# A change to a kernel

A Trainium2 kernel in Tile for eight cores. Each change is traced through the code before it is run; then its result is given, and at the end why.

## The inputs

From the reference program:

~~~python
D_MODEL = 1024
BATCH = 1
SEQ = 1024
DEPTH = 1
CHUNK = 64
MEM_TOKENS = 256
SSM_WIDTH = D_MODEL // 2
SSM_GROUP_CH = 16
SSM_GROUPS = SSM_WIDTH // SSM_GROUP_CH
SSM_STATE = 64
FOX_WIDTH = D_MODEL - SSM_WIDTH
FOX_HEAD_DIM = 64
FOX_HEADS = FOX_WIDTH // FOX_HEAD_DIM
Q_BLOCK = 128
IN_PROJ_COLS = SSM_WIDTH + 3 * FOX_WIDTH + FOX_HEADS
XA_HEADS = 4
XA_HEAD_DIM = D_MODEL // XA_HEADS
FFN_HIDDEN = int(math.ceil(8 * D_MODEL / 3 / 256) * 256)
RMS_EPS = 1e-6
NEG_INF = -1e30
DT_MIN = 1e-3
DT_MAX = 1e-1
kernel_name = "hybrid_s5_fox_memxattn_block"
~~~

The reference program's inputs, by name, type and shape, before any split over the cores:

~~~text
x: bfloat16 [1, 1024, 1024]
mem: bfloat16 [1, 256, 1024]
mix_pre_g: bfloat16 [1024]
w_in: bfloat16 [1024, 2056]
ssm_a_re: bfloat16 [32, 64]
ssm_a_im: bfloat16 [32, 64]
ssm_log_dt: bfloat16 [32]
ssm_b_re: bfloat16 [32, 64, 16]
ssm_b_im: bfloat16 [32, 64, 16]
ssm_c_re: bfloat16 [32, 16, 64]
ssm_c_im: bfloat16 [32, 16, 64]
ssm_d: bfloat16 [512]
ssm_glu_w: bfloat16 [512, 512]
ssm_glu_b: bfloat16 [512]
fox_f_bias: bfloat16 [8]
ssm_out_g: bfloat16 [512]
fox_out_g: bfloat16 [512]
w_out: bfloat16 [1024, 1024]
mix_post_g: bfloat16 [1024]
xa_pre_g: bfloat16 [1024]
mem_g: bfloat16 [1024]
xa_wq: bfloat16 [1024, 1024]
xa_wkv: bfloat16 [1024, 2048]
xa_wo: bfloat16 [1024, 1024]
xa_post_g: bfloat16 [1024]
ffn_pre_g: bfloat16 [1024]
w_gate: bfloat16 [1024, 2816]
w_up: bfloat16 [1024, 2816]
w_down: bfloat16 [2816, 1024]
ffn_post_g: bfloat16 [1024]
~~~

## The kernel

This version passes the check below. Parts that the changes do not touch are left out, as marked.

~~~python
import math
from contextlib import ExitStack
import concourse.bass as bass
import concourse.tile as tile
from concourse import mybir
BF = mybir.dt.bfloat16
FH = mybir.dt.float16
F32 = mybir.dt.float32
ALU = mybir.AluOpType
ACT = mybir.ActivationFunctionType
AX = mybir.AxisListType
P = 128
TWO_PI = 6.2831845
MAGIC = 12582912.0
# ... lines 15 to 34 left out
def bc(ap, axis, n):
    u = ap.unsqueeze(axis)
    shape = list(u.shape)
    shape[axis] = n
    return u.broadcast_to(shape)
# ... lines 40 to 43 left out
def _body(tc, ins, outs):
    nc = tc.nc
    V, S, G, T, Y = nc.vector, nc.scalar, nc.gpsimd, nc.tensor, nc.sync
# ... lines 47 to 49 left out
    with ctx:
        per = ctx.enter_context(tc.sbuf_pool(name="per", bufs=1))
        ps = ctx.enter_context(tc.psum_pool(name="ps", bufs=1))
        def bank(shape, dt=F32, name="bk"):
            return ps.tile(shape, dt, name=name, tag="s", bufs=3)
        def mbank(shape, dt=F32, name="mb"):
            return ps.tile(shape, dt, name=name, tag="m", bufs=1)
        def wide(shape, dt=F32, name="wd"):
            return ps.tile(shape, dt, name=name, tag="w", bufs=2)
        pidS = S.partition_id()
        pidY = Y.partition_id()
        ident = per.tile([P, P], BF, name="ident")
        idh = per.tile([P, P], FH, name="idh")
# ... lines 63 to 65 left out
        glw = per.tile([64, 8, 512], BF, name="glw", tag="glw")
        mn_all = per.tile([P, 8, 2048], FH, name="mn_all", tag="mnall")
        gt = per.tile([64, 8, P], FH, name="gt")
        fx = per.tile([P, 8, 64], FH, name="fx")
# ... lines 70 to 73 left out
        gains = per.tile([P, 32], F32, name="gains")
        gmem, gxa, gffn = gains[:, 0:8], gains[:, 8:16], gains[:, 16:24]
        gso, gfo = gains[:, 24:28], gains[:, 28:32]
        glb = per.tile([1, 512], BF, name="glb")
        ones = per.tile([P, P], BF, name="ones")
# ... lines 79 to 81 left out
        ea = early_stack.enter_context(tc.sbuf_pool(name="early", bufs=1))
        xp = early_stack.enter_context(tc.sbuf_pool(name="xp", bufs=1))
        wr = ea.tile([P, 8, 4, 64], BF, name="wr", tag="rot")
        wf = ea.tile([P, 8, 1], BF, name="wf")
        gmn = ea.tile([8, P], BF, name="gmn")
        gn = ea.tile([32, P], BF, name="gn")
# ... lines 88 to 94 left out
        for i in range(4):
            xq.append(xp.tile([P, 2, 1024], BF, name=f"x{i}", offset=i * 4096))
# ... lines 97 to 99 left out
        def load_w(b):
            S.dma_start(out=wr[:, :, b], in_=win[:, :, bass.ds(pidS * 64 + b * 512, 64)])
        def rstd_of(dst, ssq, n, eps):
            w = ssq.shape[1]
            tmp = per.tile([P, w], F32, name="ms", tag="ms", bufs=4)
            G.tensor_scalar(out=tmp[:], in0=ssq, scalar1=1.0 / n, scalar2=eps,
                            op0=ALU.mult, op1=ALU.add)
            G.tensor_tensor(out=dst, in0=tmp[:], in1=mhalf[:, 0:w], op=ALU.pow)
        def rstd_of2(dst, sa, sb, eps):
            tmp = per.tile([P, 1], F32, name="ms1", tag="ms", bufs=4)
            G.tensor_scalar(out=tmp[:], in0=sa, scalar1=sb, scalar2=eps,
                            op0=ALU.add, op1=ALU.add)
            G.tensor_tensor(out=dst, in0=tmp[:], in1=mhalf[:, 0:1], op=ALU.pow)
        def early(shape, dt, name, **kw):
            return ea.tile(shape, dt, name=name, **kw)
        def t2k(name):
            return ea.tile([P, 512], F32, name=name, tag="t2k", bufs=4)
        def frac_neg(dst, src, tmp):
            V.tensor_scalar(out=tmp, in0=src, scalar1=MAGIC, scalar2=None, op0=ALU.add)
            V.scalar_tensor_tensor(out=dst, in0=tmp, scalar=MAGIC, in1=src,
                                   op0=ALU.subtract, op1=ALU.subtract)
# ... lines 121 to 133 left out
        S.dma_start(out=wf[:], in_=win[:, :, bass.ds(pidS + 2048, 1)])
        xt = [xq[i // 2][:, i % 2] for i in range(8)]
        G.memset(ident[:], 0.0)
        G.affine_select(out=ident[:], in_=ident[:], compare_op=ALU.not_equal, fill=1.0,
                        base=0, pattern=[[-1, P]], channel_multiplier=1)
        G.dma_start(out=row[:], in_=ins["ssm_log_dt"][:].unsqueeze(0))
        G.dma_start(out=par[:, 0:4], in_=ins["ssm_a_re"].rearrange("g n -> n g"))
        G.dma_start(out=par[:, 4:8], in_=ins["ssm_a_im"].rearrange("g n -> n g"))
        G.dma_start(out=par[:, 8:72].rearrange("p (g j) -> p g j", g=4),
                    in_=ins["ssm_b_re"].rearrange("g n j -> n g j"))
        G.dma_start(out=par[:, 72:136].rearrange("p (g j) -> p g j", g=4),
                    in_=ins["ssm_b_im"].rearrange("g n j -> n g j"))
        G.dma_start(out=c_b[:, 0], in_=ins["ssm_c_re"].rearrange("g i n -> (g i) n"))
        G.dma_start(out=c_b[:, 1], in_=ins["ssm_c_im"].rearrange("g i n -> (g i) n"))
        for o, n, k in ((0, 8, "mem_g"), (8, 8, "xa_pre_g"), (16, 8, "ffn_pre_g"),
                        (24, 4, "ssm_out_g"), (28, 4, "fox_out_g")):
            Y.dma_start(out=gn[o:o + n], in_=ins[k].rearrange("(k p) -> k p", p=P))
# ... lines 151 to 153 left out
        rsx = early([P, 8], F32, "rsx")
        xT = xp.tile([P, 8, 1024], BF, name="xT", offset=16384)
        rB = early([P, 2, 512], F32, "rB")
        qa = early([69, 1024], FH, "qa")
        ka = early([69, 1024], FH, "ka")
        uT = early([P, 1024], FH, "uT")
        vN = early([P, 8, 65], FH, "vN")
# ... lines 161 to 163 left out
        sgn = early([P, 1], F32, "sgn")
# ... lines 165 to 168 left out
        hpi = early([P, 1], F32, "hpi")
        o8 = early([P, 8], F32, "o8")
        kc = early([P, 8, 5], FH, "kc")
        qc = early([P, 8, 5], FH, "qc")
        V.memset(ones[:], 1.0)
        V.memset(mhalf[:], -0.5)
        V.memset(vN[:, :, 64:65], 1.0)
        V.memset(sgn[0:64], 1.0)
        V.memset(sgn[64:128], -1.0)
        V.memset(dph[0:64], 0.0)
        V.memset(dph[64:128], 0.25)
        V.memset(hpi[:], TWO_PI / 4)
        V.memset(o8[:], 1.0)
        V.memset(kc[:, :, 0:2], 32.0)
        V.memset(qc[:, :, 2:5], 32.0)
        V.tensor_scalar(out=dph2[:], in0=dph[:], scalar1=0.25, scalar2=None, op0=ALU.add)
        V.tensor_scalar(out=scl[:], in0=sgn[:], scalar1=-TWO_PI, scalar2=None, op0=ALU.mult)
        V.tensor_scalar(out=scl2[:], in0=sgn[:], scalar1=TWO_PI, scalar2=None, op0=ALU.mult)
        V.tensor_copy(out=idh[:], in_=ident[:])
        V.tensor_copy(out=idf[:], in_=ident[:])
        V.tensor_copy(out=idd[:], in_=bc(ident[0:64, 0:64], 1, 2))
# ... lines 190 to 192 left out
        ch = early([P, P], F32, "ch")
        gp = early([P, 4, 16, 16], BF, "gp")
        cm2 = early([P, 4, 8, 16], BF, "cm2")
        ex = early([P, 4, 15, 16], BF, "ex")
        adiag = early([P, 8, 16], BF, "adiag")
        pin = early([P, 4, 15, 16], BF, "pin")
        pot = early([P, 8, 7, 16], BF, "pot")
        tri = early([P, P], F32, "tri")
        onf = early([P, P], F32, "onf")
        mq = early([P, P], BF, "mq")
        mk = early([P, P], BF, "mk")
        cdup = early([64, 2, 2, 64], BF, "cdup")
        G.iota(kk[:], pattern=[[1, 9]], base=0, channel_multiplier=0,
               allow_small_or_imprecise_dtypes=True)
        G.iota(ch[:], pattern=[[1, P]], base=0, channel_multiplier=0,
               allow_small_or_imprecise_dtypes=True)
        G.memset(gp[:, :, 0:7], 0.0)
        G.memset(ex[:], 0.0)
        for k in range(8):
            G.tensor_copy(out=adiag[:, 7 - k], in_=ident[:, k * 16:(k + 1) * 16])
# ... lines 213 to 241 left out
        wAh = early([P, 8, P], FH, "wAh")
        wBh = early([P, 8, 64], FH, "wBh")
        wVh = early([P, 8, 65], FH, "wVh")
        gmix = early([P, 8], F32, "gmix")
        def square_x(tt):
            sq = per.tile([P, 1024], BF, name="sq", tag="sqj", bufs=2)
            S.activation(out=sq[:], in_=xt[tt], func=ACT.Square, accum_out=ssx[:, tt:tt + 1])
        def xpose(tt):
            tp = bank([P, 8, P], BF, "tp")
            for k in range(8):
                T.transpose(out=tp[:, k], in_=xt[tt][:, k * 128:(k + 1) * 128], identity=ident[:])
            return tp
        def xevac(tt, tp):
            V.tensor_copy(out=xT[:, :, tt * 128:(tt + 1) * 128], in_=tp[:])
        pab = [wide([P, 2, 512], F32, "pab") for _ in range(2)]
        def passA(g):
            for k in range(8):
                T.matmul(out=pab[g][:, 0], lhsT=wAh[:, k], rhs=xT[:, k, g * 512:g * 512 + 512],
                         start=k == 0, stop=k == 7)
        def passB(g):
            for k in range(8):
                T.matmul(out=pab[g][0:64, 1], lhsT=wBh[:, k], rhs=xT[:, k, g * 512:g * 512 + 512],
                         start=k == 0, stop=k == 7)
        def passV(g):
            pv = bank([P, 4, 65], F32, "pv")
            for j in range(4):
                tt = 4 * g + j
                for k in range(8):
                    T.matmul(out=pv[:, j], lhsT=xT[:, k, tt * 128:(tt + 1) * 128],
                             rhs=wVh[:, k], start=k == 0, stop=k == 7)
            return pv
        def stats_x(g):
            gs = slice(4 * g, 4 * g + 4)
            rstd_of(rsx[:, gs], ssx[:, gs], 1024, EPS)
        def rows_x(g):
            rbp = bank([P, 512], F32, "rbp")
            for j in range(4):
                T.matmul(out=rbp[:, j * 128:(j + 1) * 128], lhsT=bc(rsx[:, 4 * g + j], 1, P),
                         rhs=idf[:], start=True, stop=True)
            S.copy(out=rB[:, g], in_=rbp[:])
        def evac_u(g):
            V.tensor_tensor(out=uT[64:128, g * 512:g * 512 + 512], in0=pab[g][64:128, 0],
                            in1=rB[64:128, g], op=ALU.mult)
        def evac_q(g):
            V.tensor_tensor(out=qa[0:64, g * 512:g * 512 + 512], in0=pab[g][0:64, 0],
                            in1=rB[0:64, g], op=ALU.mult)
        def evac_k(g):
            V.tensor_tensor(out=ka[0:64, g * 512:g * 512 + 512], in0=pab[g][0:64, 1],
                            in1=rB[0:64, g], op=ALU.mult)
        def evac_f(g, pv):
            gs = slice(4 * g, 4 * g + 4)
            V.tensor_tensor(out=fN[:, gs], in0=pv[:, :, 64], in1=rsx[:, gs], op=ALU.mult)
        def evac_v(g, pv):
# ... lines 295 to 300 stand in the diff
        xevac(1, tp1)
        for tt in range(4):
            square_x(tt)
        gps = mbank([P, 8], BF, "gps")
        T.transpose(out=gps[:], in_=gmn[:], identity=ident[0:8, 0:8])
# ... lines 306 to 311 stand in the diff
        V.tensor_tensor(out=wAh[:, :, 64:128], in0=wr[:, :, 0], in1=bc(gmix[:], 2, 64), op=ALU.mult)
        xevac(3, tp3)
        stats_x(0)
# ... lines 315 to 323 stand in the diff
                 start=True, stop=True)
        T.matmul(out=pp[:, 136:140], lhsT=ones[0:1], rhs=row[:], start=True, stop=True)
        prm = early([P, 140], F32, "prm")
        V.tensor_copy(out=prm[:], in_=pp[:])
        are, aim = prm[:, 0:4], prm[:, 4:8]
        bre = prm[:, 8:72].rearrange("p (g j) -> p g j", g=4)
        bim = prm[:, 72:136].rearrange("p (g j) -> p g j", g=4)
        ldt = prm[:, 136:140]
        dtt = early([P, 4], F32, "dtt")
        lam = early([P, 4], F32, "lam")
        th = early([P, 4], F32, "th")
        tmp4 = early([P, 4], F32, "tmp4")
        thn = early([P, 4], F32, "thn")
        ph8 = early([P, 4], F32, "ph8")
        phr = early([P, 4], F32, "phr")
        NA = 4 * 9
        arg = early([P, 2 * NA + 8], F32, "arg")
        argt = early([P, 2 * NA + 8], F32, "argt")
        sc = early([P, 2 * NA + 8], F32, "sc")
        rk = early([P, NA], F32, "rk")
        rk3 = rk[:].rearrange("p (g k) -> p g k", g=4)
# ... lines 345 to 408 stand in the diff
        abi = early([P, 4], F32, "abi")
# ... lines 410 to 431 stand in the diff
        bbi = early([P, 4, 16], F32, "bbi")
        u64 = early([P, 4, 16], F32, "u64")
        w64 = early([P, 4, 16], F32, "w64")
        V.tensor_tensor(out=bbi[:], in0=bc(fre[:], 2, 16), in1=bim, op=ALU.mult)
        V.tensor_tensor(out=w64[:], in0=bc(fim[:], 2, 16), in1=bre, op=ALU.mult)
        V.tensor_tensor(out=bbr[:], in0=bc(fre[:], 2, 16), in1=bre, op=ALU.mult)
# ... lines 438 to 443 stand in the diff
        hu4 = hu[:].rearrange("p (g k j) -> p g k j", g=4, k=8)
        hb = early([P, 4, P], BF, "hb")
        G.tensor_tensor(out=hu4, in0=bc(bbi[:], 2, 8), in1=bc(t2[:, :, 0:8], 3, 16), op=ALU.mult)
# ... lines 447 to 466 stand in the diff
            pf = pin[64:128, g].rearrange("p b j -> p (b j)")
            for k in range(8):
# ... lines 469 to 496 stand in the diff
            T.matmul(out=w0[:, g * 128:(g + 1) * 128], lhsT=bm[:, g, 0:128], rhs=us[:, g],
                     start=True, stop=True)
        for g in range(4):
            T.matmul(out=w1[:, g * 128:(g + 1) * 128], lhsT=bm[:, g, 64:192], rhs=us[:, g],
                     start=True, stop=True)
        V.tensor_tensor_scan(out=li[:], data0=o8[:], data1=lf[:], initial=0.0, op0=ALU.mult,
                             op1=ALU.add)
        V.tensor_sub(out=li[:], in0=li[:], in1=lf[:])
        G.memset(onf[:], 1.0)
# ... lines 506 to 534 stand in the diff
        G.tensor_scalar(out=cm2[:], in0=gc[:, :, 1:9], scalar1=scl[:, 0:1],
                        scalar2=1.0 / TWO_PI, op0=ALU.mult, op1=ALU.mult)
# ... lines 537 to 571 stand in the diff
        pts = {}
        def smax(qt):
            n = (qt + 1) * 128
            sm = wide([P, 1024], F32, "sm")
            for c0 in range(0, n, 512):
                cn = min(512, n - c0)
                last = c0 + cn == n
                T.matmul(out=sm[:, c0:c0 + cn], lhsT=qa[:, qt * 128:(qt + 1) * 128],
                         rhs=ka[:, c0:c0 + cn], start=True, stop=not last)
                if last:
                    T.matmul(out=sm[:, n - 128:n], lhsT=ident[:], rhs=mq[:], start=False,
                             stop=True)
            V.reduce_max(out=mx[:, qt:qt + 1], in_=sm[:, 0:n], axis=AX.X)
        def qrows(hf):
            hs = slice(4 * hf, 4 * hf + 4)
            V.tensor_scalar(out=qc[:, hs, 0], in0=mx[:, hs], scalar1=-1.0 / 32, scalar2=None, op0=ALU.mult)
            V.scalar_tensor_tensor(out=qc[:, hs, 1], in0=mx[:, hs], scalar=-1.0 / 32, in1=qc[:, hs, 0],
                                   op0=ALU.mult, op1=ALU.subtract)
            qp = bank([P, 512], F32, "qp")
            for j in range(4):
                T.matmul(out=qp[64:69, j * 128:(j + 1) * 128], lhsT=qc[:, 4 * hf + j],
                         rhs=idh[:], start=True, stop=True)
            S.copy(out=qa[64:69, hf * 512:hf * 512 + 512], in_=qp[64:69])
        def scores(hf, kt):
            q0 = max(kt * 128, hf * 512)
            n = hf * 512 + 512 - q0
            diag = kt * 128 >= hf * 512
            st = bank([P, 512], F32, "st")
            T.matmul(out=st[:, 0:n], lhsT=ka[:, kt * 128:(kt + 1) * 128],
                     rhs=qa[:, q0:q0 + n], start=True, stop=not diag)
            if diag:
                T.matmul(out=st[:, 0:128], lhsT=ident[:], rhs=mk[:], start=False, stop=True)
            pt = xp.tile([P, 512], FH, name=f"pt{hf}_{kt}", offset=16384 + 1024 * (4 * hf + kt))
            S.activation(out=pt[:, 512 - n:512], in_=st[:, 0:n], func=ACT.Exp)
            pts[hf, kt] = pt
        def values(hf):
            hs = slice(4 * hf, 4 * hf + 4)
            ov = bank([P, 4, 65], F32, "ov")
            for j in range(4):
                qt = 4 * hf + j
                for kt in range(qt + 1):
                    T.matmul(out=ov[:, j], lhsT=pts[hf, kt][:, j * 128:(j + 1) * 128],
                             rhs=vN[:, kt], start=kt == 0, stop=kt == qt)
            V.reciprocal(out=rs8[:, hs], in_=ov[:, :, 64])
            V.tensor_tensor(out=fsend[:, hs], in0=ov[:, :, 0:64], in1=bc(rs8[:, hs], 2, 64),
# ... lines 617 to 650 stand in the diff
        smax(5)
        smax(6)
        values(0)
        smax(7)
        qrows(1)
        for kt in range(8):
            scores(1, kt)
        values(1)
        cc.remote_dma_broadcast_einops(fx[:], fsend[:], remote_sem=sem_fx,
                                       rearrange="R p S c -> S p R c")
        ssm_ = early([P, 1], F32, "ssm_")
        rsm = early([P, 1], F32, "rsm")
        sq = per.tile([P, 1024], BF, name="sq", tag="sqj", bufs=2)
# ... lines 664 to 669 stand in the diff
        V.tensor_tensor(out=memT[:], in0=mtp[:], in1=bc(gmem, 2, P), op=ALU.mult)
        wqT = xp.tile([P, 2, 1024], FH, name="wqT", offset=0)
        for dt in range(2):
            wtp = bank([P, 8, P], BF, "wtp")
            for k in range(8):
                T.transpose(out=wtp[:, k], in_=wq[:, k, dt * 128:(dt + 1) * 128], identity=ident[:])
            S.copy(out=wqT[:, dt].rearrange("p (k q) -> p k q", k=8), in_=wtp[:])
        rbm = mbank([P, P], F32, "rbm")
        T.matmul(out=rbm[:], lhsT=bc(rsm[:, 0], 1, P), rhs=idf[:], start=True, stop=True)
        rBm = early([P, P], F32, "rBm")
        S.copy(out=rBm[:], in_=rbm[:])
        kvp = bank([P, 4, P], F32, "kvp")
        for i, w in enumerate((wk, wv)):
            for dt in range(2):
                for k in range(8):
                    T.matmul(out=kvp[:, 2 * i + dt], lhsT=w[:, k, dt * 128:(dt + 1) * 128],
                             rhs=memT[:, k], start=k == 0, stop=k == 7)
        kvT = xp.tile([P, 4, P], FH, name="kvT", offset=6144)
        V.tensor_tensor(out=kvT[:, 0:2], in0=kvp[:, 0:2], in1=bc(rBm[:], 1, 2), op=ALU.mult)
        S.copy(out=kvT[:, 2:4], in_=kvp[:, 2:4])
        mn = xp.tile([P, 2048], FH, name="mn", offset=8192)
        for hf in range(2):
            mp = bank([P, 4, P], F32, "mp")
            for j in range(4):
                k = 4 * hf + j
                for dt in range(2):
                    T.matmul(out=mp[:, j], lhsT=wqT[:, dt, k * 128:(k + 1) * 128],
                             rhs=kvT[:, dt], start=dt == 0, stop=dt == 1)
            V.tensor_tensor(out=mn[:, hf * 512:hf * 512 + 512].rearrange("p (k m) -> p k m", k=4),
                            in0=mp[:], in1=bc(gxa[:, 4 * hf:4 * hf + 4], 2, P), op=ALU.mult)
        for hf in range(2):
            np_ = bank([P, 512], F32, "np_")
            for dt in range(2):
                T.matmul(out=np_[:], lhsT=kvT[:, 2 + dt], rhs=wo[:, dt, hf * 512:hf * 512 + 512],
                         start=dt == 0, stop=dt == 1)
            S.activation(out=mn[:, 1024 + hf * 512:1536 + hf * 512], in_=np_[:], func=ACT.Copy,
                         scale=rsm[:, 0:1])
        cc.remote_dma_broadcast_einops(mn_all[:], mn[:], remote_sem=sem_mn, repeat="R p c -> S p R c")
        order.close()
        cc.wait_inc(sem_gt, 16, acquire=[gt[:]])
        cc.wait_inc(sem_fx, 16, acquire=[fx[:]])
        cc.wait_inc(sem_mn, 16, acquire=[mn_all[:]])
        coll.close()
        early_stack.close()
        ph = ctx.enter_context(tc.sbuf_pool(name="ph", bufs=1, reuse_waits="tile"))
        la = ctx.enter_context(tc.sbuf_pool(name="late", bufs=1, reuse_waits="tile"))
        off = 0
        for i, (c0, cn) in list(enumerate(HC))[1:]:
            for lst, src, nm in ((wgc, wgd, "wg"), (wuc, wud, "wu")):
                t = la.tile([P, 8, cn], BF, name=f"{nm}{i}", offset=off)
                off += 16 * cn
                Y.dma_start(out=t[:], in_=src[:, :, c0:c0 + cn])
                lst.append(t)
# ... lines 723 to 731 left out
        glp = bank([P, 512], F32, "glp")
        T.matmul(out=glp[:], lhsT=two[:], rhs=glb[:], start=True, stop=False)
        for r in range(8):
            T.matmul(out=glp[:], lhsT=gt[:, r], rhs=glw[:, r], start=False, stop=r == 7)
        gnp = bank([P, 512], F32, "gnp")
# ... lines 737 to 740 left out
        S.activation(out=sg[:], in_=glp[:], func=ACT.Tanh, scale=0.5)
        ys = ph.tile([P, 512], FH, name="ys")
        V.scalar_tensor_tensor(out=ys[:], in0=sg[:], scalar=1.0, in1=gnp[:], op0=ALU.add, op1=ALU.mult)
        fxf = fx[:].rearrange("p r c -> p (r c)")
        ftp = mbank([P, 4, P], FH, "ftp")
        for k in range(4):
            T.transpose(out=ftp[:, k], in_=fxf[:, k * 128:(k + 1) * 128], identity=idh[:])
        fT = ph.tile([P, 4, P], FH, name="fT")
        V.tensor_tensor(out=fT[:], in0=ftp[:], in1=bc(gfo, 2, P), op=ALU.mult)
        sq = per.tile([P, 1024], BF, name="sq", tag="sqj", bufs=2)
        S.activation(out=sq[:, 0:512], in_=fxf, func=ACT.Square, accum_out=st2[:, 1:2])
        rstd_of(rr2[:, 1:2], st2[:, 1:2], 512, EPS)
        pB = wide([P, 1024], F32, "pB")
        for hf in range(2):
# ... lines 755 to 757 left out
        ytp = bank([P, 4, P], FH, "ytp")
        for k in range(4):
            T.transpose(out=ytp[:, k], in_=ys[:, k * 128:(k + 1) * 128], identity=idh[:])
        ysT = ph.tile([P, 4, P], FH, name="ysT")
        V.tensor_tensor(out=ysT[:], in0=ytp[:], in1=bc(gso, 2, P), op=ALU.mult)
        sq = per.tile([P, 1024], BF, name="sq", tag="sqj", bufs=2)
        S.activation(out=sq[:, 0:512], in_=ys[:], func=ACT.Square, accum_out=st2[:, 0:1])
        rstd_of(rr2[:, 0:1], st2[:, 0:1], 512, 4 * EPS)
        zA = ph.tile([P, 1024], F32, name="zA")
        for hf in range(2):
            S.activation(out=zA[:, hf * 512:hf * 512 + 512], in_=pB[:, hf * 512:hf * 512 + 512],
                         func=ACT.Copy, scale=rr2[:, 1:2])
        pA = wide([P, 1024], F32, "pA")
        for hf in range(2):
# ... lines 772 to 777 left out
        def postnorm(zsrc, res, gpost, name, out_dt=FH):
            i = sidx[0]
            sidx[0] += 1
            zg = ph.tile([P, 1024], F32, name="zg", tag="zg", bufs=1)
            for hf in range(2):
                sl = slice(hf * 512, hf * 512 + 512)
                z = zsrc(hf)
                sq = per.tile([P, 1024], BF, name="sq", tag="sqj", bufs=2)
                S.activation(out=sq[:, 0:512], in_=z, func=ACT.Square, scale=1.0 / 32,
# ... lines 787 to 790 left out
            for hf in range(2):
                sl = slice(hf * 512, hf * 512 + 512)
                V.scalar_tensor_tensor(out=xn[:, sl], in0=zg[:, sl], scalar=rst[:, i:i + 1],
                                       in1=res[:, sl], op0=ALU.mult, op1=ALU.add)
            return xn
        def z1(hf):
            sl = slice(hf * 512, hf * 512 + 512)
            V.scalar_tensor_tensor(out=zA[:, sl], in0=pA[:, sl], scalar=rr2[:, 0:1], in1=zA[:, sl],
                                   op0=ALU.mult, op1=ALU.add)
            return zA[:, sl]
        x1 = postnorm(z1, xown, g_mpost, "x1")
        def pre_transpose(xn, gain, name):
            i = sidx[0]
            sidx[0] += 1
            hT = ph.tile([P, 8, P], FH, name=name, tag="hT", bufs=1)
            for hf in range(2):
                sl = slice(hf * 512, hf * 512 + 512)
                tp = bank([P, 4, P], FH, "tph")
                for j in range(4):
                    T.transpose(out=tp[:, j], in_=xn[:, hf * 512 + j * 128:hf * 512 + (j + 1) * 128],
                                identity=idh[:])
                if gain is None:
                    V.tensor_copy(out=hT[:, 4 * hf:4 * hf + 4], in_=tp[:])
                else:
                    V.tensor_tensor(out=hT[:, 4 * hf:4 * hf + 4], in0=tp[:],
                                    in1=bc(gain[:, 4 * hf:4 * hf + 4], 2, P), op=ALU.mult)
                sq = per.tile([P, 1024], BF, name="sq", tag="sqj", bufs=2)
                S.activation(out=sq[:, 0:512], in_=xn[:, sl], func=ACT.Square, scale=1.0 / 32,
# ... lines 819 to 823 left out
        V.tensor_scalar(out=scp[:], in0=rs_h2, scalar1=1.0 / 16.0, scalar2=None, op0=ALU.mult)
        scn = ph.tile([P, 1], F32, name="scn")
        V.tensor_scalar(out=scn[:], in0=rs_h2, scalar1=-1.0 / 16.0, scalar2=None, op0=ALU.mult)
# ... lines 827 to 832 left out
        pa_ = ph.tile([P, 1024], FH, name="pa_")
        pxT = ph.tile([P, 8, P], FH, name="pxT")
        ox = wide([P, 1024], F32, "ox")
        for hf in range(2):
# ... lines 837 to 845 left out
            for h in (2 * hf, 2 * hf + 1):
                S.activation(out=pa_[:, h * 256:(h + 1) * 256], in_=sx[:, h * 256:(h + 1) * 256],
                             func=ACT.Exp, scale=scp[:, 0:1], bias=bia[:, h:h + 1],
                             accum_out=sma[:, h:h + 1])
                V.reciprocal(out=rca[:, h:h + 1], in_=sma[:, h:h + 1])
                V.tensor_scalar(out=pa_[:, h * 256:(h + 1) * 256], in0=pa_[:, h * 256:(h + 1) * 256],
                                scalar1=rca[:, h:h + 1], scalar2=None, op0=ALU.mult)
            ptp = bank([P, 4, P], FH, "ptp")
            for j in range(4):
                T.transpose(out=ptp[:, j], in_=pa_[:, hf * 512 + j * 128:hf * 512 + (j + 1) * 128],
                            identity=idh[:])
# ... lines 857 to 882 left out
        for i, (c0, cn) in enumerate(HC):
            gp_ = bank([P, 512], F32, "gp_")
# ... lines 885 to 887 left out
            up_ = bank([P, 512], F32, "up_")
# ... lines 889 to 891 left out
            sl_ = ph.tile([P, 512], BF, name="sl_", tag="sl_", bufs=2)
            S.activation(out=sl_[:, 0:cn], in_=gp_[:, 0:cn], func=ACT.Silu, scale=rs_h3)
            hid = ph.tile([P, 512], BF, name="hid", tag="hid", bufs=2)
# ... lines 895 to 898 left out
            htp = bank([P, 4, P], BF, "htp")
            for j in range(cn // 128):
                T.transpose(out=htp[:, j], in_=hid[:, j * 128:(j + 1) * 128], identity=ident[:])
            hidT = ph.tile([P, 4, P], BF, name="hidT", tag="hidT", bufs=2)
# ... lines 903 to 908 left out
        ga = la.tile([P, 8, 1024], BF, name="ga_out", offset=0)
        with tc.collective(replica_groups=groups, shared_outs=[ga[:]], sems=1) as c2:
            (s2,) = c2.sems
            c2.remote_dma_broadcast_einops(ga[:], x3[:], remote_sem=s2, repeat="R p c -> S p R c")
            c2.wait_inc(s2, 16, acquire=[ga[:]])
        for r in range(8):
            eng = Y if r % 2 == 0 else S
            eng.dma_start(out=out[0, r * 128:(r + 1) * 128, :], in_=ga[:, r])
~~~

## The check

Each version is built for the chip and then run in the instruction-level simulator with its race detector on. The run must end, and the outputs must be finite and agree with the reference within bounds. A version can fail by a data race, a semaphore race, a deadlock, NaN or inf, wrong values, a read of memory that it has not written, or a refusal by the build. The simulator fills memory that was never written with NaN and refuses most reads of bytes that still belong to an earlier tile. Tile gives a tile its slot at its first write; tiles of one tag take their slots in the order in which the code first writes them, while other ready work may be reordered; a deadlock over slots is found when the kernel is built.

## Change 1, to the kernel above

~~~diff
--- before.py
+++ after.py
@@ -295,6 +295,14 @@
             gs = slice(4 * g, 4 * g + 4)
             V.tensor_tensor(out=vN[:, gs, 0:64], in0=pv[:, :, 0:64], in1=bc(rsx[:, gs], 2, 64),
                             op=ALU.mult)
+        junk = early([P, 1], F32, "junk")
+        def preload(func):
+            S.activation(out=junk[:], in_=hpi[:], func=func)
+        def warm(n):
+            wp = mbank([P, 512], F32, "wp")
+            for _ in range(n):
+                T.matmul(out=wp[:], lhsT=ones[:], rhs=bc(ones[:], 1, 4), start=True, stop=True)
+        warm(6)
         tp0 = xpose(0)
         xevac(0, tp0)
         tp1 = xpose(1)
@@ -306,6 +314,7 @@
         V.tensor_copy(out=gmix[:], in_=gps[:])
         tp2 = xpose(2)
         tp3 = xpose(3)
+        warm(3)
         V.scalar_tensor_tensor(out=wAh[:, :, 0:64], in0=wr[:, :, 1], scalar=0.125,
                                in1=bc(gmix[:], 2, 64), op0=ALU.mult, op1=ALU.mult)
         xevac(2, tp2)
@@ -315,9 +324,6 @@
         G.tensor_tensor(out=wBh[:], in0=wr[:, :, 2], in1=bc(gmix[:], 2, 64), op=ALU.mult)
         G.tensor_tensor(out=wVh[:, :, 0:64], in0=wr[:, :, 3], in1=bc(gmix[:], 2, 64), op=ALU.mult)
         G.tensor_tensor(out=wVh[:, :, 64:65], in0=wf[:], in1=bc(gmix[:], 2, 1), op=ALU.mult)
-        G.memset(pin[:], 0.0)
-        for g in range(4):
-            G.tensor_copy(out=pin[64:128, g, 7], in_=ident[64:128, 64 + g * 16:80 + g * 16])
         passA(0)
         pp = mbank([P, 140], F32, "pp")
         T.matmul(out=pp[:, 0:136], lhsT=idd[:].rearrange("p h n -> p (h n)"), rhs=par[:],
@@ -345,64 +351,72 @@
         rot = early([P, 2, 512], F32, "rot", tag="rot")
         den = early([P, 4], F32, "den")
         u4 = early([P, 4], F32, "u4")
+        w4 = early([P, 4], F32, "w4")
         a0 = arg[:, 0:NA].rearrange("p (g k) -> p g k", g=4)
         a1 = arg[:, NA:2 * NA].rearrange("p (g k) -> p g k", g=4)
         S.activation(out=dtt[:], in_=ldt, func=ACT.Exp)
         rows_x(0)
-        tp4 = xpose(4)
-        tp5 = xpose(5)
+        passB(0)
+        G.tensor_tensor(out=den[:], in0=are, in1=are, op=ALU.mult)
+        G.tensor_tensor(out=w4[:], in0=aim, in1=aim, op=ALU.mult)
+        G.tensor_tensor(out=den[:], in0=den[:], in1=w4[:], op=ALU.add)
         V.tensor_mul(out=lam[:], in0=are, in1=dtt[:])
         V.scalar_tensor_tensor(out=th[:], in0=aim, scalar=1.0 / (2 * math.pi), in1=dtt[:],
                                op0=ALU.mult, op1=ALU.mult)
         V.tensor_tensor(out=rk3, in0=bc(lam[:], 2, 9), in1=bc(kk[:], 1, 4), op=ALU.mult)
         S.activation(out=rk[:], in_=rk[:], func=ACT.Exp)
-        square_x(4)
-        square_x(5)
+        tp4 = xpose(4)
+        tp5 = xpose(5)
+        for tt in range(4, 8):
+            square_x(tt)
         frac_neg(thn[:], th[:], tmp4[:])
+        V.tensor_scalar(out=ph8[:], in0=thn[:], scalar1=-8.0, scalar2=None, op0=ALU.mult)
         V.tensor_scalar(out=th[:], in0=thn[:], scalar1=-1.0, scalar2=None, op0=ALU.mult)
-        V.tensor_scalar(out=ph8[:], in0=thn[:], scalar1=-8.0, scalar2=None, op0=ALU.mult)
+        V.tensor_scalar(out=tmp4[:], in0=ph8[:], scalar1=MAGIC, scalar2=None, op0=ALU.add)
         V.tensor_tensor(out=a0, in0=bc(th[:], 2, 9), in1=bc(kk[:], 1, 4), op=ALU.mult)
-        frac_neg(phr[:], ph8[:], tmp4[:])
+        V.scalar_tensor_tensor(out=phr[:], in0=tmp4[:], scalar=MAGIC, in1=ph8[:],
+                               op0=ALU.subtract, op1=ALU.subtract)
+        G.tensor_tensor(out=rot[:, 1].rearrange("p (g c) -> p g c", g=4), in0=bc(phr[:], 2, P),
+                        in1=bc(ch[:], 1, 4), op=ALU.mult)
         V.tensor_scalar(out=a1, in0=a0, scalar1=dph[:, 0:1], scalar2=None, op0=ALU.add)
         V.tensor_scalar(out=a0, in0=a0, scalar1=dph2[:, 0:1], scalar2=None, op0=ALU.add)
         V.tensor_scalar(out=arg[:, 2 * NA:2 * NA + 4], in0=th[:], scalar1=0.25, scalar2=None,
                         op0=ALU.add)
         V.tensor_copy(out=arg[:, 2 * NA + 4:2 * NA + 8], in_=th[:])
-        V.tensor_tensor(out=rot[:, 1].rearrange("p (g c) -> p g c", g=4), in0=bc(phr[:], 2, P),
-                        in1=bc(ch[:], 1, 4), op=ALU.mult)
+        xevac(4, tp4)
         frac_neg(sc[:], arg[:], argt[:])
-        xevac(4, tp4)
+        xevac(5, tp5)
+        tp6 = xpose(6)
+        tp7 = xpose(7)
+        xevac(6, tp6)
+        xevac(7, tp7)
+        stats_x(1)
         rtm = t2k("rtm")
         rfr = t2k("rfr")
         rab = t2k("rab")
         V.tensor_scalar(out=rtm[:], in0=rot[:, 1], scalar1=MAGIC, scalar2=None, op0=ALU.add)
-        xevac(5, tp5)
+        evac_u(0)
         V.scalar_tensor_tensor(out=rfr[:], in0=rtm[:], scalar=MAGIC, in1=rot[:, 1],
                                op0=ALU.subtract, op1=ALU.subtract)
-        passB(0)
-        tp6 = xpose(6)
-        xevac(6, tp6)
-        tp7 = xpose(7)
-        xevac(7, tp7)
-        square_x(6)
-        square_x(7)
-        stats_x(1)
+        pv0 = passV(0)
+        evac_f(0, pv0)
         S.activation(out=sc[:], in_=sc[:], func=ACT.Sin, scale=-TWO_PI)
+        passA(1)
+        rows_x(1)
         S.activation(out=rab[:], in_=rfr[:], func=ACT.Abs)
         S.activation(out=rot[:, 1], in_=rfr[:], func=ACT.Sin, scale=scl2[:, 0:1])
         S.activation(out=rot[:, 0], in_=rab[:], func=ACT.Sin, scale=-TWO_PI, bias=hpi[:, 0:1])
+        preload(ACT.Softplus)
+        G.memset(pin[:], 0.0)
+        for g in range(4):
+            G.tensor_copy(out=pin[64:128, g, 7], in_=ident[64:128, 64 + g * 16:80 + g * 16])
         G.tensor_copy(out=cdup[:], in_=bc(c_b[:], 2, 2))
         cT = early([P, 2, 64], F32, "cT")
         cps = mbank([P, 2, 64], BF, "cps")
         for ri in range(2):
             T.transpose(out=cps[:, ri], in_=cdup[:, ri].rearrange("p h n -> p (h n)"),
                         identity=ident[0:64, 0:64])
-        pv0 = passV(0)
-        evac_u(0)
-        evac_q(0)
-        evac_f(0, pv0)
-        evac_v(0, pv0)
-        V.tensor_copy(out=cT[:], in_=cps[:])
+        S.copy(out=cT[:], in_=cps[:])
         t1 = early([P, 4, 9], F32, "t1")
         t2 = early([P, 4, 9], F32, "t2")
         abr = early([P, 4], F32, "abr")
@@ -410,22 +424,19 @@
         fre = early([P, 4], F32, "fre")
         fim = early([P, 4], F32, "fim")
         v4 = early([P, 4], F32, "v4")
-        V.tensor_mul(out=den[:], in0=are, in1=are)
-        V.tensor_mul(out=u4[:], in0=aim, in1=aim)
-        V.tensor_mul(out=t1[:], in0=rk3, in1=sc[:, 0:NA].rearrange("p (g k) -> p g k", g=4))
-        V.tensor_mul(out=t2[:], in0=rk3, in1=sc[:, NA:2 * NA].rearrange("p (g k) -> p g k", g=4))
+        V.reciprocal(out=den[:], in_=den[:])
         V.tensor_mul(out=abr[:], in0=rk3[:, :, 1], in1=sc[:, 2 * NA:2 * NA + 4])
         V.tensor_mul(out=abi[:], in0=rk3[:, :, 1], in1=sc[:, 2 * NA + 4:2 * NA + 8])
-        V.tensor_add(out=den[:], in0=den[:], in1=u4[:])
+        V.tensor_scalar(out=den[:], in0=den[:], scalar1=sgn[:, 0:1], scalar2=None, op0=ALU.mult)
         V.tensor_scalar(out=abr[:], in0=abr[:], scalar1=-1.0, scalar2=None, op0=ALU.add)
         V.tensor_mul(out=u4[:], in0=abi[:], in1=aim)
         V.tensor_mul(out=fim[:], in0=abi[:], in1=are)
-        V.reciprocal(out=den[:], in_=den[:])
         V.tensor_mul(out=fre[:], in0=abr[:], in1=are)
         V.tensor_mul(out=v4[:], in0=abr[:], in1=aim)
-        V.tensor_scalar(out=den[:], in0=den[:], scalar1=sgn[:, 0:1], scalar2=None, op0=ALU.mult)
+        V.tensor_mul(out=t2[:], in0=rk3, in1=sc[:, NA:2 * NA].rearrange("p (g k) -> p g k", g=4))
         V.tensor_add(out=fre[:], in0=fre[:], in1=u4[:])
         V.tensor_sub(out=fim[:], in0=fim[:], in1=v4[:])
+        V.tensor_mul(out=t1[:], in0=rk3, in1=sc[:, 0:NA].rearrange("p (g k) -> p g k", g=4))
         V.tensor_mul(out=fre[:], in0=fre[:], in1=den[:])
         V.tensor_mul(out=fim[:], in0=fim[:], in1=den[:])
         bbr = early([P, 4, 16], F32, "bbr")
@@ -438,6 +449,7 @@
         V.tensor_tensor(out=u64[:], in0=bc(fim[:], 2, 16), in1=bim, op=ALU.mult)
         V.tensor_add(out=bbi[:], in0=bbi[:], in1=w64[:])
         V.tensor_sub(out=bbr[:], in0=bbr[:], in1=u64[:])
+        evac_u(1)
         hh = t2k("hh")
         hu = t2k("hu")
         hh4 = hh[:].rearrange("p (g k j) -> p g k j", g=4, k=8)
@@ -447,20 +459,19 @@
         V.tensor_tensor(out=hh4, in0=bc(bbr[:], 2, 8), in1=bc(t1[:, :, 0:8], 3, 16), op=ALU.mult)
         cre = bc(cT[:, 0].rearrange("p (g i) -> p g i", g=4), 2, 9)
         cim = bc(cT[:, 1].rearrange("p (g i) -> p g i", g=4), 2, 9)
-        ga = early([P, 4, 9, 16], F32, "ga", tag="gu", bufs=2)
-        gb = early([P, 4, 9, 16], F32, "gb", tag="gu", bufs=2)
+        ga = early([P, 4, 9, 16], F32, "ga")
+        gb = early([P, 4, 9, 16], F32, "gb")
+        gc = early([P, 4, 9, 16], F32, "gc")
+        gd = early([P, 4, 9, 16], F32, "gd", tag="wAh")
         G.tensor_tensor(out=gb[:], in0=cim, in1=bc(t2[:], 3, 16), op=ALU.mult)
         dec = early([P, 4, P], F32, "dec")
         G.tensor_copy(out=dec[:], in_=bc(rk3[:, :, 8], 2, P))
         G.memset(dec[:, :, 0:1], 0.0)
-        passA(1)
-        rows_x(1)
         pv1 = passV(1)
-        evac_k(0)
+        evac_f(1, pv1)
+        V.tensor_tensor(out=ga[:], in0=cre, in1=bc(t1[:], 3, 16), op=ALU.mult)
         V.tensor_sub(out=hb[:].rearrange("p g c -> p (g c)"), in0=hh[:], in1=hu[:])
-        evac_u(1)
-        evac_f(1, pv1)
-        evac_v(1, pv1)
+        V.tensor_copy(out=ex[:, :, 7], in_=hb[:, :, 0:16])
         us_ps = bank([P, 4, P], F32, "us_ps")
         u8 = uT[64:128].rearrange("p (c s) -> p s c", s=8)
         for g in range(4):
@@ -469,28 +480,25 @@
                 T.matmul(out=us_ps[:, g], lhsT=pf[:, (7 - k) * 16:(7 - k) * 16 + 128],
                          rhs=u8[:, 7 - k], start=k == 0, stop=k == 7)
         us = early([P, 4, P], FH, "us")
-        hps = bank([P, 4, P], BF, "hps")
-        for g in range(4):
-            T.transpose(out=hps[:, g], in_=hb[:, g], identity=ident[:])
-        bm = early([P, 4, 192], BF, "bm")
         gdp = mbank([P, 65], F32, "gdp")
         T.matmul(out=gdp[:], lhsT=ones[0:1], rhs=row2[:], start=True, stop=True)
         prd = early([P, 65], F32, "prd")
-        gtp = mbank([P, 32], BF, "gtp")
-        T.transpose(out=gtp[:], in_=gn[:], identity=ident[0:32, 0:32])
-        V.tensor_copy(out=prd[:], in_=gdp[:])
-        V.tensor_copy(out=gains[:], in_=gtp[:])
+        S.copy(out=prd[:], in_=gdp[:])
         d_b, fb = prd[:, 0:64], prd[:, 64:65]
         nfb = early([P, 1], F32, "nfb")
         V.tensor_scalar(out=nfb[:], in0=fb, scalar1=-1.0, scalar2=None, op0=ALU.mult)
         lf = early([P, 8], F32, "lf")
         li = early([P, 8], F32, "li")
+        hps = mbank([P, 4, P], BF, "hps")
+        for g in range(4):
+            T.transpose(out=hps[:, g], in_=hb[:, g], identity=ident[:])
+        bm = early([P, 4, 192], BF, "bm")
+        V.tensor_sub(out=gp[:, :, 7:16], in0=ga[:], in1=gb[:])
         S.activation(out=lf[:], in_=fN[:], func=ACT.Softplus, scale=-1.0, bias=nfb[:, 0:1])
+        S.copy(out=us[:], in_=us_ps[:])
         V.tensor_copy(out=bm[:, :, 0:128], in_=hps[:])
-        S.copy(out=us[:], in_=us_ps[:])
         S.copy(out=bm[:, :, 128:192], in_=hps[:, :, 0:64])
-        evac_q(1)
-        passB(1)
+        preload(ACT.Gelu_apprx_tanh)
         w0 = bank([P, 512], F32, "w0")
         w1 = bank([P, 512], F32, "w1")
         for g in range(4):
@@ -506,29 +514,10 @@
         G.memset(tri[:], 1.0)
         G.affine_select(out=tri[:], in_=tri[:], compare_op=ALU.is_ge, fill=0.0, base=0,
                         pattern=[[1, P]], channel_multiplier=-1)
-        cps2 = bank([P, 8], F32, "cps2")
+        cps2 = mbank([P, 8], F32, "cps2")
         T.matmul(out=cps2[:], lhsT=tri[:], rhs=lf[:], start=True, stop=False)
         T.matmul(out=cps2[:], lhsT=onf[:], rhs=li[:], start=False, stop=True)
-        z0 = t2k("z0")
-        z1 = t2k("z1")
-        V.tensor_tensor(out=z0[:], in0=w0[:], in1=rot[:, 0], op=ALU.mult)
-        V.tensor_tensor(out=z1[:], in0=w1[:], in1=rot[:, 1], op=ALU.mult)
-        nc0 = early([P, 8], F32, "nc0")
-        V.tensor_scalar(out=nc0[:], in0=cps2[:], scalar1=1.0 / 32, scalar2=None, op0=ALU.mult)
-        V.tensor_add(out=z0[:], in0=z0[:], in1=z1[:])
-        V.tensor_copy(out=kc[:, :, 2], in_=nc0[:])
-        V.tensor_sub(out=nc0[:], in0=nc0[:], in1=kc[:, :, 2])
-        V.tensor_copy(out=kc[:, :, 3], in_=nc0[:])
-        zz = t2k("zz")
-        V.tensor_tensor_scan(out=zz[:], data0=dec[:].rearrange("p g c -> p (g c)"), data1=z0[:],
-                             initial=0.0, op0=ALU.mult, op1=ALU.add)
-        V.tensor_sub(out=nc0[:], in0=nc0[:], in1=kc[:, :, 3])
-        V.tensor_copy(out=kc[:, :, 4], in_=nc0[:])
-        V.tensor_tensor(out=ga[:], in0=cre, in1=bc(t1[:], 3, 16), op=ALU.mult)
-        V.tensor_sub(out=gp[:, :, 7:16], in0=ga[:], in1=gb[:])
-        V.tensor_copy(out=ex[:, :, 7], in_=hb[:, :, 0:16])
-        gc = early([P, 4, 9, 16], F32, "gc", tag="gu", bufs=2)
-        gd = early([P, 4, 9, 16], F32, "gd", tag="gu", bufs=2)
+        passB(1)
         G.tensor_tensor(out=gc[:, :, 1:9], in0=cre[:, :, 1:9], in1=bc(t2[:, :, 1:9], 3, 16), op=ALU.mult)
         G.tensor_tensor(out=gd[:, :, 1:9], in0=cim[:, :, 1:9], in1=bc(t1[:, :, 1:9], 3, 16), op=ALU.mult)
         G.tensor_tensor(out=gc[:, :, 1:9], in0=gc[:, :, 1:9], in1=gd[:, :, 1:9], op=ALU.add)
@@ -537,35 +526,66 @@
         dg = early([P, 4, P], BF, "dg")
         G.tensor_tensor(out=dg[:].rearrange("p g (t i) -> p g t i", t=8), in0=bc(adiag[:], 1, 4),
                         in1=bc(d_b.rearrange("p (g i) -> p g i", g=4), 2, 8), op=ALU.mult)
-        G.memset(mq[:], 0.0)
-        G.affine_select(out=mq[:], in_=mq[:], compare_op=ALU.is_ge, fill=-1e30, base=0,
-                        pattern=[[-1, P]], channel_multiplier=1)
-        G.memset(mk[:], 0.0)
-        G.affine_select(out=mk[:], in_=mk[:], compare_op=ALU.is_ge, fill=-1e30, base=0,
-                        pattern=[[1, P]], channel_multiplier=-1)
-        G.memset(pot[:], 0.0)
-        G.tensor_copy(out=pot[:, :, 3], in_=ident[:].rearrange("p (t i) -> p t i", t=8))
+        z0 = t2k("z0")
+        z1 = t2k("z1")
+        zz = t2k("zz")
+        nc0 = early([P, 8], F32, "nc0")
+        V.tensor_tensor(out=z0[:], in0=w0[:], in1=rot[:, 0], op=ALU.mult)
+        V.tensor_scalar(out=nc0[:], in0=cps2[:], scalar1=1.0 / 32, scalar2=None, op0=ALU.mult)
+        V.tensor_tensor(out=z1[:], in0=w1[:], in1=rot[:, 1], op=ALU.mult)
+        V.tensor_copy(out=kc[:, :, 2], in_=nc0[:])
+        V.tensor_add(out=z0[:], in0=z0[:], in1=z1[:])
+        V.tensor_sub(out=nc0[:], in0=nc0[:], in1=kc[:, :, 2])
+        V.tensor_tensor_scan(out=zz[:], data0=dec[:].rearrange("p g c -> p (g c)"), data1=z0[:],
+                             initial=0.0, op0=ALU.mult, op1=ALU.add)
+        V.tensor_copy(out=kc[:, :, 3], in_=nc0[:])
+        V.tensor_sub(out=nc0[:], in0=nc0[:], in1=kc[:, :, 3])
+        zc = early([P, 4, P], BF, "zc")
+        zs = early([P, 4, P], BF, "zs")
+        V.tensor_tensor(out=zc[:].rearrange("p g c -> p (g c)"), in0=zz[:], in1=rot[:, 0], op=ALU.mult)
+        V.tensor_copy(out=kc[:, :, 4], in_=nc0[:])
+        V.tensor_tensor(out=zs[:].rearrange("p g c -> p (g c)"), in0=zz[:], in1=rot[:, 1], op=ALU.mult)
+        evac_q(0)
+        evac_k(0)
         tz = bank([P, 4, P], F32, "tz")
         for g in range(4):
             exf = ex[:, g].rearrange("p b j -> p (b j)")
             gpf = gp[:, g].rearrange("p b i -> p (b i)")
             for k in range(8):
                 T.matmul(out=tz[:, g], lhsT=exf[:, (7 - k) * 16:(7 - k) * 16 + 128],
-                         rhs=gpf[:, k * 16:k * 16 + 128], start=k == 0, stop=k == 7)
+                         rhs=gpf[:, k * 16:k * 16 + 128], start=k == 0, stop=False)
+            T.matmul(out=tz[:, g], lhsT=ident[:], rhs=dg[:, g], start=False, stop=True)
+        tzs = early([P, 4, P], BF, "tzs")
+        S.copy(out=tzs[:], in_=tz[:])
         kp = [bank([P, 512], F32, "kp") for _ in range(2)]
         for hf in range(2):
             for j in range(4):
                 T.matmul(out=kp[hf][64:69, j * 128:(j + 1) * 128], lhsT=kc[:, 4 * hf + j],
                          rhs=idh[:], start=True, stop=True)
-        zc = early([P, 4, P], BF, "zc")
-        zs = early([P, 4, P], BF, "zs")
-        V.tensor_tensor(out=zc[:].rearrange("p g c -> p (g c)"), in0=zz[:], in1=rot[:, 0], op=ALU.mult)
-        V.tensor_tensor(out=zs[:].rearrange("p g c -> p (g c)"), in0=zz[:], in1=rot[:, 1], op=ALU.mult)
-        tzs = early([P, 4, P], BF, "tzs")
-        V.tensor_tensor(out=tzs[:], in0=tz[:], in1=dg[:], op=ALU.add)
+        G.memset(mq[:], 0.0)
+        G.affine_select(out=mq[:], in_=mq[:], compare_op=ALU.is_ge, fill=-1e30, base=0,
+                        pattern=[[-1, P]], channel_multiplier=1)
+        G.memset(pot[:], 0.0)
+        G.tensor_copy(out=pot[:, :, 3], in_=ident[:].rearrange("p (t i) -> p t i", t=8))
+        G.memset(mk[:], 0.0)
+        G.affine_select(out=mk[:], in_=mk[:], compare_op=ALU.is_ge, fill=-1e30, base=0,
+                        pattern=[[1, P]], channel_multiplier=-1)
         S.copy(out=ka[64:69, 0:512], in_=kp[0][64:69])
+        yps = bank([P, 4, P], F32, "yps")
+        for g in range(4):
+            T.matmul(out=yps[:, g], lhsT=tzs[:, g], rhs=us[:, g], start=True, stop=False)
+            T.matmul(out=yps[:, g, 1:128], lhsT=gp[:, g, 8:16].rearrange("p b i -> p (b i)"),
+                     rhs=zc[:, g, 0:127], start=False, stop=False)
+            T.matmul(out=yps[:, g, 1:128], lhsT=cm2[:, g].rearrange("p b i -> p (b i)"),
+                     rhs=zs[:, g, 0:127], start=False, stop=True)
+        ygl = early([P, 4, P], FH, "ygl")
+        S.activation(out=ygl[:], in_=yps[:], func=ACT.Gelu_apprx_tanh)
+        preload(ACT.Exp)
         S.copy(out=ka[64:69, 512:1024], in_=kp[1][64:69])
-        evac_k(1)
+        for g, pv in ((0, pv0), (1, pv1)):
+            for j in range(4):
+                S.activation(out=vN[:, 4 * g + j, 0:64], in_=pv[:, j, 0:64], func=ACT.Copy,
+                             scale=rsx[:, 4 * g + j:4 * g + j + 1])
         mx = early([P, 8], F32, "mx")
         fsend = xp.tile([P, 8, 64], FH, name="fsend", offset=30720)
         rs8 = early([P, 8], F32, "rs8")
@@ -617,34 +637,26 @@
                             op=ALU.mult)
         smax(0)
         smax(1)
-        yps = bank([P, 4, P], F32, "yps")
-        for g in range(4):
-            T.matmul(out=yps[:, g], lhsT=tzs[:, g], rhs=us[:, g], start=True, stop=False)
-            T.matmul(out=yps[:, g, 1:128], lhsT=gp[:, g, 8:16].rearrange("p b i -> p (b i)"),
-                     rhs=zc[:, g, 0:127], start=False, stop=False)
-            T.matmul(out=yps[:, g, 1:128], lhsT=cm2[:, g].rearrange("p b i -> p (b i)"),
-                     rhs=zs[:, g, 0:127], start=False, stop=True)
-        ygl = early([P, 4, P], FH, "ygl")
-        S.activation(out=ygl[:], in_=yps[:], func=ACT.Gelu_apprx_tanh)
         smax(2)
         smax(3)
         gT = xp.tile([64, 1024], FH, name="gT", offset=28672)
         g8 = gT[:].rearrange("p (c t) -> p t c", t=8)
+        go = []
         for hf in range(2):
-            go = bank([P, 4, P], F32, "go")
+            go.append(bank([P, 4, P], F32, "go"))
             for tl in range(4):
                 t = hf * 4 + tl
                 pf = pot[:, t].rearrange("p b i -> p (b i)")
                 for g in range(4):
-                    T.matmul(out=go[0:64, tl], lhsT=pf[:, (3 - g) * 16:(3 - g) * 16 + 64],
+                    T.matmul(out=go[hf][0:64, tl], lhsT=pf[:, (3 - g) * 16:(3 - g) * 16 + 64],
                              rhs=ygl[:, g], start=g == 0, stop=g == 3)
-            if hf == 0:
-                S.copy(out=g8[:, 0:4], in_=go[0:64])
-            else:
-                V.tensor_copy(out=g8[:, 4:8], in_=go[0:64])
+        S.copy(out=g8[:, 0:4], in_=go[0][0:64])
+        V.tensor_copy(out=g8[:, 4:8], in_=go[1][0:64])
         cc.remote_dma_broadcast_einops(gt[:], gT[:], remote_sem=sem_gt,
                                        rearrange="R p (S t) -> S p R t")
         qrows(0)
+        evac_k(1)
+        evac_q(1)
         smax(4)
         for kt in range(4):
             scores(0, kt)
@@ -664,6 +676,9 @@
         S.activation(out=sq[:], in_=mem[:], func=ACT.Square, accum_out=ssm_[:])
         rstd_of(rsm[:], ssm_[:], 1024, EPS)
         memT = xp.tile([P, 8, P], FH, name="memT", offset=4096)
+        gtp = mbank([P, 32], BF, "gtp")
+        T.transpose(out=gtp[:], in_=gn[:], identity=ident[0:32, 0:32])
+        V.tensor_copy(out=gains[:], in_=gtp[:])
         mtp = mbank([P, 8, P], BF, "mtp")
         for k in range(8):
             T.transpose(out=mtp[:, k], in_=mem[:, k * 128:(k + 1) * 128], identity=ident[:])
~~~

### Trace

1. Hunks in order.
   - 295: adds `junk`, `preload`, `warm`; `warm(6)` writes `wp` on tag "m".
   - 306: `warm(3)`.
   - 315: `pin` fill removed here.
   - 345: `passB(0)` earlier; `den`/`w4` on G; `rot[:, 1]` first written by G; xpose/xevac 4–7 regrouped; `passA(1)`, `rows_x(1)` earlier; `pin` fill re-added; `evac_q(0)`, `evac_v(0)` dropped here; `cT` copied by S.
   - 410: `den`, `t1`, `t2` reordered.
   - 438: `evac_u(1)` moved in.
   - 447: `ga`, `gb`, `gc` lose tag "gu", `gd` takes tag "wAh"; `evac_v(1)`, `evac_k(0)` leave.
   - 469: `hps` to "m"; `gtp` leaves; `gp[:, :, 7:16]` earlier.
   - 506: `cps2` to "m"; `passB(1)` here.
   - 537: `z0`..`zs` here; `dg` added by a matmul into `tz`; `yps`/`ygl` earlier; `vN` filled by S from `pv0`, `pv1`.
   - 617: `go` pair; `evac_k(1)`, `evac_q(1)` after `qrows(0)`.
   - 664: `gtp`/`gains` here.

2. `warm`: `lhsT=ones[:]`, `rhs=bc(ones[:], 1, 4)` is [128, 4, 128], 512 moving columns, into [128, 512] F32, exactly 2 KiB, one bank. `ones` is filled by `V.memset(ones[:], 1.0)` earlier. The rhs has an extra dimension of step 0 against a flat output; the counts agree, 512 and 512. No printed line shows a builder check on rank, so a small risk stays open.

3. `preload` reads `hpi`, set by `V.memset(hpi[:], TWO_PI / 4)`, and writes `junk`, which nobody reads. Softplus, Gelu and Exp of 1.57 are finite.

4. Tag "m" has one slot. First writes run wp, gps, wp, pp, cps, gdp, hps, cps2, then gtp, mtp. Could one wait on a later one? gps is freed by `V.tensor_copy(out=gmix[:], in_=gps[:])`; wp has no reader and ends with its own matmuls. pp is freed by the `prm` copy, cps by `S.copy(out=cT[:], in_=cps[:])`, gdp by the `prd` copy. hps needs `hb`, which needs `cT`-independent `bbr`, `bbi`, `t1`, `t2`; it is freed by two copies into `bm`. cps2 needs `lf`, which needs `prd` and `fN`, neither of them on a later "m" tile. The chain only points backwards.

5. Tag "s" has three slots. First writes: tp0–tp3, rbp, tp4–tp7, pv0, rbp, pv1, us_ps, w0, w1, tz, kp0, kp1, yps, go0, go1. Now pv0 and pv1 are read last by `S.activation(out=vN[:, 4 * g + j, 0:64], in_=pv[:, j, 0:64], ...)`, written after `ygl`. Suppose both are held that long, so a single slot serves the rest. w0 fills it; w1 must wait until `V.tensor_tensor(out=z0[:], in0=w0[:], ...)`, which needs w0 and `rot` only. w1 is then freed by `z1`, tz by `S.copy(out=tzs[:], in_=tz[:])`, kp0 by its copy into `ka`.

6. Next is yps, while kp1 holds the slot. Its reader `S.copy(out=ka[64:69, 512:1024], in_=kp[1][64:69])` stands after the Gelu that reads yps. Is that a cycle on S? The Gelu is not ready while yps has no slot; the copy needs kp1 alone, and ready work may be reordered ahead. Likewise the `vN` copies need only `pv0`, `pv1` and `rsx`, so they become ready soon after the V-passes. Only a strictly code-ordered S queue would close the cycle, and the stated scheduling rule is not that. The forecast therefore sees progress.

7. Tag "w", two slots of two banks: pab[0], pab[1], then sm tiles. `evac_k(1)` and `evac_q(1)` now come after `smax(0)`..`smax(3)`. pab[0] loses its last reader at `evac_q(0)`/`evac_k(0)`, placed before `tz`. sm for qt 0, 1, 2, 3 can use that slot in turn, each freed by `V.reduce_max`. pab[1] is freed before `smax(4)`. No cycle.

8. Reads of `qa`/`ka`: `smax(0)` uses columns 0:128 of both; `smax(3)` uses qa 384:512 and ka 0:512. `evac_q(0)`, `evac_k(0)` wrote rows 0:64 of 0:512, `kp[0]` wrote ka rows 64:69. `scores(0, kt)` for kt 0..3 stays below column 512 in both operands. `smax(4)` is the first to need columns 512 and up, and the two evacuations stand before it. Rows 64:69 of `qa` before `qrows` are set, if at all, in left-out lines that are not in the diff.

9. `uT`: `us_ps` reads both halves through `u8`; `evac_u(0)` and `evac_u(1)` (after `rows_x(1)`) precede. `pin` is cleared and its block 7 filled by G before that matmul.

10. `rot` shares a tag with `wr`. `wr` is last read by the `wAh`, `wBh`, `wVh` builds, all before G's write of `rot[:, 1]`, so the slot passes on cleanly. V reads it into `rtm` and `rfr`, and S then overwrites it by the Sin. `phr` keeps its formula: `tmp4 = ph8 + MAGIC`, then `tmp4 - MAGIC - ph8`.

11. `gd` with tag "wAh": `wAh` is 8·128·2 = 2048 bytes, `gd` 4·9·16·4 = 2304. The readers of `wAh` are `passA(0)` and `passA(1)`, both earlier in the code. If the tags did not meet, `gd` would be only a separate tile. SBUF grows by about 2.5 KiB; the total cannot be formed from the printed lines.

12. `den`: G computes are² + aim² from `prm`, in SBUF; V takes the reciprocal and then the sign. Same value. `t1`, `t2` are still written before `hh`, `hu`, `ga`, `gb`.

13. `tz` with `dg`: per g, eight matmuls with `start=k == 0, stop=False`, then `lhsT=ident[:], rhs=dg[:, g], start=False`. The identity transposed gives `dg` itself, added on set bits. Does the next g's start wipe this? The Trainium skill's PSUM page says a first matmul clears bits over the bank and not data; group g is already complete by then, and its columns are not accumulated again. `dg` is written by G before the loop.

14. `ga`, `gb` are ready before `gp[:, :, 7:16]`; `ex[:, :, 7]` follows `hb`. In `kc` the subtractions still alternate 2, 3, 4 before the `kp` matmuls. `vN` holds pv·rsx as before, by Copy with a [P,1] scale, the form `zA` also uses; column 64 keeps its memset.

15. `gT` at xp offset 28672 lies inside `xT` (16384 to 32768). The last `xT` readers are `passB(1)` and `passV(1)`, before `go`; Tile holds the write for them. `go0` and `go1` have separate readers.

16. `gains` moves late: its first reader from there is `memT` with `gmem`, directly after the copy. No printed line between the old and the new place reads it.

17. Weighing: no certain fault was found. The riskiest new access is yps taking a "s" slot while pv0, pv1 and kp1 may hold all three; `S.copy(out=ka[64:69, 512:1024], in_=kp[1][64:69])`, which depends on kp1 only, closes it. Leftover risks are the rank of `warm`'s rhs and the space total. The version is expected to pass.

Verdict before the run: it passes the check (chance of passing: 80 in 100).

### Result

The version deadlocked.

~~~text
concourse.bass_interp.DeadlockException: Deadlock detected!
Tile wd0_1323 (needed by I-1324, InstDMACopy from kernel.py::883) is waiting for a slot of tag 'wout' of pool 'per' (bufs=1); all of that tag's slots are held by wo_all_106.
Tile wd1_1325 (needed by I-1326, InstDMACopy from kernel.py::885) is waiting for a slot of tag 'glw' of pool 'per' (bufs=1); all of that tag's slots are held by glw_107.
Tile wd2_1327 (needed by I-1328, InstDMACopy from kernel.py::887) is waiting for a slot of tag 'mnall' of pool 'per' (bufs=1); all of that tag's slots are held by mn_all_108.
Tile yps_766 (needed by I-767, InstMatmult from kernel.py::576) is waiting for a slot of tag 's' of pool 'ps' (bufs=3); all of that tag's slots are held by kp_746, pv_453, pv_563.
If the tiles on a line above must be live at the same time, raise bufs= for their tag or give some of them another tag.
Core 0, ins I-768, InstMatmult from kernel.py::577 deadlocked waiting for instruction I-767, InstMatmult from kernel.py::576 to start in instruction I-768
Core 0, ins I-769, InstMatmult from kernel.py::579 deadlocked waiting for instruction I-767, InstMatmult from kernel.py::576 to start in instruction I-769
Core 0, ins I-769, InstMatmult from kernel.py::579 deadlocked waiting for instruction I-768, InstMatmult from kernel.py::577 to start in instruction I-769
Core 0, ins I-770, InstMatmult from kernel.py::576 deadlocked waiting for instruction I-767, InstMatmult from kernel.py::576 to start in instruction I-770
Core 0, ins I-770, InstMatmult from kernel.py::576 deadlocked waiting for instruction I-769, InstMatmult from kernel.py::579 to start in instruction I-770
Core 0, ins I-771, InstMatmult from kernel.py::577 deadlocked waiting for instruction I-770, InstMatmult from kernel.py::576 to start in instruction I-771
Core 0, ins I-771, InstMatmult from kernel.py::577 deadlocked waiting for instruction I-769, InstMatmult from kernel.py::579 to start in instruction I-771
[cut]
~~~

## Trying a fix

The message's "s" line has yps_766 waiting for one of three slots held by pv_453, pv_563 and kp_746: pv0, pv1 and kp[1]. Its first matmul is I-767. The change reads pv0 and pv1 last in the `vN` copies and kp[1] in the copy into `ka[64:69, 512:1024]`. All stand on S after the Gelu that reads yps. Step 6 formed this cycle and dismissed it by assuming S reorders; the scheduler held code order there, likely through the context that `order.close()` ends. The wd0, wd1 and wd2 lines concern late loads, likely only downstream; the rest is cut. A repair can free one slot before yps. Moving the kp[1] copy above yps does so and keeps the Gelu before the `vN` copies. No other printed "s" tile has the last readers of all its holders written behind its own reader.

~~~diff
--- before.py
+++ after.py
@@ -572,4 +572,5 @@
                         pattern=[[1, P]], channel_multiplier=-1)
         S.copy(out=ka[64:69, 0:512], in_=kp[0][64:69])
+        S.copy(out=ka[64:69, 512:1024], in_=kp[1][64:69])
         yps = bank([P, 4, P], F32, "yps")
         for g in range(4):
@@ -582,5 +583,4 @@
         S.activation(out=ygl[:], in_=yps[:], func=ACT.Gelu_apprx_tanh)
         preload(ACT.Exp)
-        S.copy(out=ka[64:69, 512:1024], in_=kp[1][64:69])
         for g, pv in ((0, pv0), (1, pv1)):
             for j in range(4):
~~~

The kp[1] copy needs only its own matmuls, so even in strict order it gives yps a slot. The Gelu can then run, and the `vN` copies, written before the two go tiles, free pv0 and pv1. On tag "w", smax(0) to smax(3) share the slot of pab[0], and pab[1] is freed before smax(4). No tile or byte is added. What stays open is a fault in left-out lines that the deadlock hid, such as a race or an ordering rule. Chance of passing: 85 in 100.

The patched version passed the check.

The pass confirms that releasing kp[1] ahead of yps ends the cycle, and no hidden second fault showed; the patched version was not run on a chip. That `order.close()` ends the context which kept code order remains a guess at left-out lines. The patch cures the fault and gives up only the copy's place behind the Gelu. The `vN` copies still hold two slots across the Gelu and could move too.

## Why change 1 failed

The deciding rule comes from the code and the message: a tag with `bufs=3` gives a fourth tile no slot until the last reader of a held one has run, so the build cannot go on when the last reader of every held tile is kept behind the consumer of the waiting tile on an engine that keeps code order. One holder whose last reader comes earlier is enough, as the patched version shows.

Before the change, `evac_v(0, pv0)`, `evac_v(1, pv1)` and both copies out of `kp` were written before `yps`, so its slot never depended on its own reader.

On a chip. The build stops while the instructions are being ordered, so no program exists and nothing reaches a chip.

The trace in hindsight. Step 6 found the exact cycle and closed it wrongly, and step 17 repeated the closing. It said "the copy needs kp1 alone, and ready work may be reordered ahead", turning "may" into a promise that S would take the copy before the Gelu. It also passed the `vN` copies as "ready soon after the V-passes", although they are written after the Gelu as well.

A count in code order at the first write to `yps` would have shown three live tiles against `bufs=3`. Only an order on S other than the written one would escape.

Step 5's slot succession up to `kp[0]` holds. In the patched version it extends through `kp[1]` to `yps`, still on a single slot, because `pv0` and `pv1` keep theirs until after the Gelu. Step 11's 2.5 KiB recounts as 2304 + 256 = 2560 bytes, small names aside, and agrees.

To carry over. When a change moves the last readers of a tag's tiles later, or another tile's first write earlier, count the live tiles of the tag in code order at each first write. If every holder's freeing reader is written behind the consumer of the waiting tile on the same engine, do not rely on permitted reordering to break the cycle. If every such reader needs the waiting tile's result, directly or through other instructions, no reordering can break it.
